# Fused post-norm and pre-norm: cross and gained sums moved to separate PSUM banks, vector-engine reduction chain and scaling loop reordered

A Trainium2 kernel in raw Bass, reviewed for correctness before it was run.

## The reference

~~~python
import math
import jax
import jax.numpy as jnp
from jax import lax
import numpy as np
D_MODEL = 1024
BATCH = 1
SEQ = 512
DEPTH = 2
GRID_W = 64
CTX_LEN = 256
F32 = jnp.float32
EPS = 1e-6
NEG = -1e30
N_MOD = 9
FFN_RESIDUAL = 0.5
D_FF = 256 * math.ceil(8 * D_MODEL / 3 / 256)
HEAD_DIM = 64
A_Q_HEADS = D_MODEL // (2 * HEAD_DIM)
A_KV_HEADS = max(1, A_Q_HEADS // 4)
WINDOW = 128
BLOCK = 128
ROPE_BASE = 10000.0
R_DIM = 64
R_HEADS = D_MODEL // (2 * R_DIM)
R_CHUNK = 128
R_MIN_EXP = 5.0
A_Q_W = A_Q_HEADS * HEAD_DIM
A_KV_W = A_KV_HEADS * HEAD_DIM
R_W = R_HEADS * R_DIM
Q_WIDTHS = (A_Q_W, R_W, R_W)
KV_WIDTHS = (A_KV_W, A_KV_W, R_W, R_W)
Q_SIDE = sum(Q_WIDTHS)
IN_W = Q_SIDE + sum(KV_WIDTHS)
MIX_W = A_Q_W + R_W
HY_EMB = 33
HY_ORDER = 64
HY_SHORT = 3
HY_MAX_DECAY = math.log(1e-2) / 0.3
HY_MIN_DECAY = math.log(1e-2) / 1.5
N_EVEN = (DEPTH + 1) // 2
N_ODD = DEPTH // 2
kernel_name = 'hybrid_swa_retention_hyena_prefix_dit'
def rmsnorm(x, g):
    xf = x.astype(F32)
    y = xf * lax.rsqrt(jnp.mean(xf * xf, -1, keepdims=True) + EPS)
    return (y * g.astype(F32)).astype(x.dtype)
def adaln_in(x, g, m, i):
    return rmsnorm(x, g) * (1.0 + m[:, :, 3 * i + 1]) + m[:, :, 3 * i]
def adaln_out(x, y, g, m, i, w):
    return x + w * m[:, :, 3 * i + 2] * rmsnorm(y, g)
def swiglu(h, w_gate, w_up, w_down):
    return (jax.nn.silu(h @ w_gate) * (h @ w_up)) @ w_down
def macaron_half(s, m, i, g_pre, g_post, w_gate, w_up, w_down):
    h = adaln_in(s, g_pre, m, i)
    return adaln_out(s, swiglu(h, w_gate, w_up, w_down), g_post, m, i, FFN_RESIDUAL)
def split_cols(z, widths):
    idx = np.cumsum(widths)[:-1].tolist()
    return jnp.split(z, idx, axis=-1)
def heads(a, d):
    return a.reshape(a.shape[0], a.shape[1], -1, d)
def axial_rope(L):
    n_rows = L // GRID_W
    row = jnp.repeat(jnp.arange(n_rows, dtype=F32), GRID_W)
    col = jnp.tile(jnp.arange(GRID_W, dtype=F32), n_rows)
    nf = HEAD_DIM // 4
    inv = ROPE_BASE ** (-jnp.arange(nf, dtype=F32) / nf)
    ang = jnp.concatenate([row[:, None] * inv, col[:, None] * inv], -1)
    return jnp.cos(ang), jnp.sin(ang)
def line_rope(L, d):
    inv = ROPE_BASE ** (-jnp.linspace(0.0, 1.0, d // 2, dtype=F32))
    ang = jnp.arange(L, dtype=F32)[:, None] * inv
    return jnp.cos(ang), jnp.sin(ang)
def apply_rope(x, cos, sin):
    half = x.shape[-1] // 2
    x1, x2 = x[..., :half], x[..., half:]
    c, s = cos[None, :, None], sin[None, :, None]
    return jnp.concatenate([x1 * c - x2 * s, x1 * s + x2 * c], -1).astype(x.dtype)
def window_attention(q, k, v, kc, vc, sink):
    Bn, L, Hq, dh = q.shape
    G = k.shape[2]
    R = Hq // G
    nb = L // BLOCK
    T = BLOCK
    qb = q.reshape(Bn, nb, T, G, R, dh)
    pad = ((0, 0), (T, T), (0, 0), (0, 0))
    kp = jnp.pad(k, pad).reshape(Bn, nb + 2, T, G, dh)
    vp = jnp.pad(v, pad).reshape(Bn, nb + 2, T, G, dh)
    kb = jnp.concatenate([kp[:, :-2], kp[:, 1:-1], kp[:, 2:]], axis=2)
    vb = jnp.concatenate([vp[:, :-2], vp[:, 1:-1], vp[:, 2:]], axis=2)
    qi = jnp.arange(T)[:, None]
    kj = jnp.arange(3 * T)[None, :]
    kpos = jnp.arange(nb)[:, None, None] * T - T + kj
    valid = (jnp.abs(kj - T - qi) <= WINDOW)[None] & (kpos >= 0) & (kpos < L)
    scale = HEAD_DIM ** -0.5
    s_loc = jnp.einsum('bnqgrd,bnkgd->bngrqk', qb, kb).astype(F32) * scale
    s_loc = jnp.where(valid[None, :, None, None], s_loc, NEG)
    s_ctx = jnp.einsum('bnqgrd,bcgd->bngrqc', qb, kc).astype(F32) * scale
    s_sink = jnp.broadcast_to(sink.astype(F32).reshape(G, R)[None, None, :, :, None, None],
                              s_loc.shape[:-1] + (1,))
    p = jax.nn.softmax(jnp.concatenate([s_loc, s_ctx, s_sink], -1), axis=-1).astype(v.dtype)
    o = (jnp.einsum('bngrqk,bnkgd->bnqgrd', p[..., :3 * T], vb)
         + jnp.einsum('bngrqc,bcgd->bnqgrd', p[..., 3 * T:-1], vc))
    return o.reshape(Bn, L, Hq * dh)
def context_attention(qc, kc, vc, sink):
    Bn, C, Hq, dh = qc.shape
    G = kc.shape[2]
    R = Hq // G
    qg = qc.reshape(Bn, C, G, R, dh)
    s = jnp.einsum('bqgrd,bkgd->bgrqk', qg, kc).astype(F32) * HEAD_DIM ** -0.5
    s_sink = jnp.broadcast_to(sink.astype(F32).reshape(G, R)[None, :, :, None, None], s.shape[:-1] + (1,))
    p = jax.nn.softmax(jnp.concatenate([s, s_sink], -1), axis=-1)[..., :-1].astype(vc.dtype)
    return jnp.einsum('bgrqk,bkgd->bqgrd', p, vc).reshape(Bn, C, Hq * dh)
def retention_chunks(q, k, v, log_g, s0):
    Bn, L, H, _ = q.shape
    dv = v.shape[-1]
    n = L // R_CHUNK
    T = R_CHUNK
    idx = jnp.arange(T, dtype=F32)
    diff = idx[:, None] - idx[None, :]
    d_in = jnp.where(diff[None] >= 0, jnp.exp(jnp.maximum(diff, 0.0)[None] * log_g[:, None, None]), 0.0)
    d_q = jnp.exp((idx + 1.0)[None, :] * log_g[:, None])
    d_k = jnp.exp((T - 1.0 - idx)[None, :] * log_g[:, None])
    d_c = jnp.exp(T * log_g)
    def to_chunks(a):
        return a.astype(F32).reshape(Bn, n, T, H, -1).transpose(1, 0, 3, 2, 4)
    def step(S, inp):
        qi, ki, vi = inp
        att = jnp.einsum('bhtd,bhsd->bhts', qi, ki) * d_in
        o = (jnp.einsum('bhts,bhse->bhte', att, vi)
             + jnp.einsum('bhtd,bhde->bhte', qi, S) * d_q[None, :, :, None])
        S = S * d_c[None, :, None, None] + jnp.einsum('bhsd,bhse->bhde', ki * d_k[None, :, :, None], vi)
        return S, o
    S, o = lax.scan(step, s0, (to_chunks(q), to_chunks(k), to_chunks(v)))
    return o.transpose(1, 0, 3, 2, 4).reshape(Bn, L, H, dv), S
def retention_final_state(k, v, log_g):
    L = k.shape[1]
    w = jnp.exp((L - 1.0 - jnp.arange(L, dtype=F32))[:, None] * log_g[None, :])
    return jnp.einsum('bthd,bthe,th->bhde', k.astype(F32), v.astype(F32), w)
def retention_out(o, g):
    o = o * lax.rsqrt(jnp.mean(o * o, -1, keepdims=True) + EPS)
    return o.reshape(o.shape[0], o.shape[1], -1).astype(g.dtype) * jax.nn.silu(g)
def even_mixer(h, hc, w_in, sink, decay_logit, w_out, rope_a, rope_r, ctx_full):
    lg_f = jax.nn.log_sigmoid(decay_logit[0].astype(F32))
    lg_b = jax.nn.log_sigmoid(decay_logit[1].astype(F32))
    z = h @ w_in
    aq, rq, rg = split_cols(z[..., :Q_SIDE], Q_WIDTHS)
    ak, av, rk, rv = split_cols(z[..., Q_SIDE:], KV_WIDTHS)
    aq = apply_rope(heads(aq, HEAD_DIM), *rope_a)
    ak = apply_rope(heads(ak, HEAD_DIM), *rope_a)
    av = heads(av, HEAD_DIM)
    rq = apply_rope(heads(rq, R_DIM), *rope_r)
    rk = apply_rope(heads(rk, R_DIM), *rope_r) * R_DIM ** -0.5
    rv = heads(rv, R_DIM)
    if ctx_full:
        zc = hc @ w_in
        aqc, rqc, rgc = split_cols(zc[..., :Q_SIDE], Q_WIDTHS)
        akc, avc, rkc, rvc = split_cols(zc[..., Q_SIDE:], KV_WIDTHS)
    else:
        akc, avc, rkc, rvc = split_cols(hc @ w_in[:, Q_SIDE:], KV_WIDTHS)
    akc, avc = heads(akc, HEAD_DIM), heads(avc, HEAD_DIM)
    rkc, rvc = heads(rkc, R_DIM) * R_DIM ** -0.5, heads(rvc, R_DIM)
    if ctx_full:
        aqc, rqc = heads(aqc, HEAD_DIM), heads(rqc, R_DIM)
        zero = jnp.zeros((hc.shape[0], R_HEADS, R_DIM, R_DIM), F32)
        oc_f, s_f = retention_chunks(rqc, rkc, rvc, lg_f, zero)
        oc_b, s_b = retention_chunks(rqc[:, ::-1], rkc[:, ::-1], rvc[:, ::-1], lg_b, zero)
        yc = jnp.concatenate([context_attention(aqc, akc, avc, sink),
                              retention_out(oc_f + oc_b[:, ::-1], rgc)], -1) @ w_out
    else:
        s_f = retention_final_state(rkc, rvc, lg_f)
        s_b = retention_final_state(rkc[:, ::-1], rvc[:, ::-1], lg_b)
        yc = None
    o_f, _ = retention_chunks(rq, rk, rv, lg_f, s_f)
    o_b, _ = retention_chunks(rq[:, ::-1], rk[:, ::-1], rv[:, ::-1], lg_b, s_b)
    a = window_attention(aq, ak, av, akc, avc, sink)
    y = jnp.concatenate([a, retention_out(o_f + o_b[:, ::-1], rg)], -1) @ w_out
    return y, yc
def hyena_filter(L, f0, fb0, f1, fb1, f2, fb2, f3, freq):
    t = jnp.linspace(0.0, 1.0, L, dtype=F32)[:, None]
    bands = (HY_EMB - 1) // 2
    w = 2.0 * math.pi * jnp.arange(L, dtype=F32)[:, None] / L
    f = jnp.linspace(1e-4, bands - 1, bands, dtype=F32)[None]
    z = jnp.concatenate([t, jnp.cos(f * w), -jnp.sin(f * w)], -1)
    fr = freq.astype(F32)
    a = jnp.sin(fr * (z @ f0.astype(F32) + fb0.astype(F32)))
    a = jnp.sin(fr * (a @ f1.astype(F32) + fb1.astype(F32)))
    a = jnp.sin(fr * (a @ f2.astype(F32) + fb2.astype(F32)))
    k = (a @ f3.astype(F32)).reshape(L, 2, D_MODEL)
    deltas = jnp.abs(jnp.linspace(HY_MIN_DECAY, HY_MAX_DECAY, D_MODEL, dtype=F32))
    k = k * jnp.exp(-t * deltas)[:, None, :]
    return k[:, 0], k[:, 1]
def bidir_fftconv(u, k_f, k_b, bias):
    L = u.shape[1]
    k = jnp.concatenate([k_f, jnp.zeros_like(k_f[:1]), k_b[:0:-1]], 0)
    uf = jnp.fft.rfft(u.astype(F32), n=2 * L, axis=1)
    kf = jnp.fft.rfft(k, n=2 * L, axis=0)
    y = jnp.fft.irfft(uf * kf[None], n=2 * L, axis=1)[:, :L]
    return (y + u.astype(F32) * bias.astype(F32)).astype(u.dtype)
def short_conv(z, w, b):
    L = z.shape[1]
    half = HY_SHORT // 2
    zp = jnp.pad(z, ((0, 0), (half, half), (0, 0)))
    return sum(zp[:, i:i + L] * w[i] for i in range(HY_SHORT)) + b
def hyena_mixer(h, w_in, b_in, w_sh, b_sh, f0, fb0, f1, fb1, f2, fb2, f3, freq, bias, w_out):
    L = h.shape[1]
    z = short_conv(h @ w_in + b_in, w_sh, b_sh)
    x0, x1, v = jnp.split(z, 3, axis=-1)
    k_f, k_b = hyena_filter(L, f0, fb0, f1, fb1, f2, fb2, f3, freq)
    y = x0 * bidir_fftconv(v * x1, k_f, k_b, bias)
    return y @ w_out
def setup_inputs(seed: int = 0) -> dict:
    key = jax.random.key(seed)
    ks = iter(jax.random.split(key, 32))
    D = D_MODEL
    def nrm(shape, s):
        return jax.random.normal(next(ks), shape, F32) * s
    expo = jnp.arange(R_HEADS, dtype=F32) + R_MIN_EXP
    decay0 = jnp.log(2.0 ** expo - 1.0)
    return {
        'x': nrm((BATCH, SEQ, D), 1.0),
        'c': nrm((BATCH, D), 1.0),
        'ctx': nrm((BATCH, CTX_LEN, D), 1.0),
        'c_ctx': nrm((D,), 1.0),
        'w_mod': nrm((DEPTH, D, N_MOD * D), 0.5 * D ** -0.5),
        'b_mod': nrm((DEPTH, N_MOD * D), 0.02),
        'norm_pre': 1.0 + nrm((DEPTH, 3, D), 0.02),
        'norm_post': 1.0 + nrm((DEPTH, 3, D), 0.02),
        'ffn_gate': nrm((DEPTH, 2, D, D_FF), D ** -0.5),
        'ffn_up': nrm((DEPTH, 2, D, D_FF), D ** -0.5),
        'ffn_down': nrm((DEPTH, 2, D_FF, D), D_FF ** -0.5),
        'mix_w_in': nrm((N_EVEN, D, IN_W), D ** -0.5),
        'attn_sink': nrm((N_EVEN, A_Q_HEADS), 0.5),
        'ret_decay': decay0 + nrm((N_EVEN, 2, R_HEADS), 0.1),
        'mix_w_out': nrm((N_EVEN, MIX_W, D), MIX_W ** -0.5),
        'hy_w_in': nrm((N_ODD, D, 3 * D), D ** -0.5),
        'hy_b_in': nrm((N_ODD, 3 * D), 0.02),
        'hy_short_w': nrm((N_ODD, HY_SHORT, 3 * D), HY_SHORT ** -0.5),
        'hy_short_b': nrm((N_ODD, 3 * D), 0.02),
        'hy_f0': nrm((N_ODD, HY_EMB, HY_ORDER), HY_EMB ** -0.5),
        'hy_fb0': nrm((N_ODD, HY_ORDER), 0.1),
        'hy_f1': nrm((N_ODD, HY_ORDER, HY_ORDER), HY_ORDER ** -0.5),
        'hy_fb1': nrm((N_ODD, HY_ORDER), 0.1),
        'hy_f2': nrm((N_ODD, HY_ORDER, HY_ORDER), HY_ORDER ** -0.5),
        'hy_fb2': nrm((N_ODD, HY_ORDER), 0.1),
        'hy_f3': nrm((N_ODD, HY_ORDER, 2 * D), 0.05 * HY_ORDER ** -0.5),
        'hy_freq': 1.0 + nrm((N_ODD, HY_ORDER), 0.02),
        'hy_bias': nrm((N_ODD, D), 1.0),
        'hy_w_out': nrm((N_ODD, D, D), D ** -0.5),
    }
def reference(x, c, ctx, c_ctx, w_mod, b_mod, norm_pre, norm_post, ffn_gate, ffn_up, ffn_down,
              mix_w_in, attn_sink, ret_decay, mix_w_out, hy_w_in, hy_b_in, hy_short_w, hy_short_b,
              hy_f0, hy_fb0, hy_f1, hy_fb1, hy_f2, hy_fb2, hy_f3, hy_freq, hy_bias, hy_w_out):
    Bn, L, D = x.shape
    rope_a = axial_rope(L)
    rope_r = line_rope(L, R_DIM)
    sc = jax.nn.silu(c)
    scc = jax.nn.silu(c_ctx)[None]
    last_reader = DEPTH - 1 if (DEPTH - 1) % 2 == 0 else DEPTH - 2
    for l in range(DEPTH):
        ctx_live = l <= last_reader
        ctx_full = l < last_reader
        m = (sc @ w_mod[l] + b_mod[l]).reshape(Bn, 1, N_MOD, D)
        mc = (scc @ w_mod[l] + b_mod[l]).reshape(1, 1, N_MOD, D)
        x = macaron_half(x, m, 0, norm_pre[l, 0], norm_post[l, 0], ffn_gate[l, 0], ffn_up[l, 0], ffn_down[l, 0])
        if ctx_live:
            ctx = macaron_half(ctx, mc, 0, norm_pre[l, 0], norm_post[l, 0],
                               ffn_gate[l, 0], ffn_up[l, 0], ffn_down[l, 0])
        h = adaln_in(x, norm_pre[l, 1], m, 1)
        hc = adaln_in(ctx, norm_pre[l, 1], mc, 1) if ctx_live else None
        if l % 2 == 0:
            e = l // 2
            y, yc = even_mixer(h, hc, mix_w_in[e], attn_sink[e], ret_decay[e], mix_w_out[e],
                               rope_a, rope_r, ctx_full)
        else:
            o = l // 2
            hp = (hy_w_in[o], hy_b_in[o], hy_short_w[o], hy_short_b[o], hy_f0[o], hy_fb0[o], hy_f1[o],
                  hy_fb1[o], hy_f2[o], hy_fb2[o], hy_f3[o], hy_freq[o], hy_bias[o], hy_w_out[o])
            y = hyena_mixer(h, *hp)
            yc = hyena_mixer(hc, *hp) if ctx_full else None
        x = adaln_out(x, y, norm_post[l, 1], m, 1, 1.0)
        x = macaron_half(x, m, 2, norm_pre[l, 2], norm_post[l, 2], ffn_gate[l, 1], ffn_up[l, 1], ffn_down[l, 1])
        if ctx_full:
            ctx = adaln_out(ctx, yc, norm_post[l, 1], mc, 1, 1.0)
            ctx = macaron_half(ctx, mc, 2, norm_pre[l, 2], norm_post[l, 2],
                               ffn_gate[l, 1], ffn_up[l, 1], ffn_down[l, 1])
    return x
_drawn_inputs = setup_inputs
def setup_inputs(seed=0):
    import zlib
    import numpy as np
    out = dict(_drawn_inputs(seed))
    spreads = {}
    factors = {'norm_pre': 3.172,
     'norm_post': 5.307,
     'attn_sink': 64.0,
     'hy_b_in': 6.024,
     'hy_short_b': 5.597,
     'hy_fb0': 4.56,
     'hy_fb1': 4.791,
     'hy_fb2': 2.941,
     'hy_freq': 8.0}
    for name, (base, spread) in spreads.items():
        noise = np.random.default_rng([zlib.crc32(name.encode()), seed]).standard_normal(out[name].shape)
        drawn = base * np.exp(spread * noise) if base else spread * noise
        out[name] = jnp.asarray(drawn.astype(out[name].dtype))
    for name, factor in factors.items():
        out[name] = (out[name] * factor).astype(out[name].dtype)
    return out
~~~

## The kernel before

This version passed the check below.

Parts that the change does not touch are left out, as marked.

~~~python
from contextlib import ExitStack
import math
import numpy as np
import concourse.bass as bass
from concourse import mybir
F32 = mybir.dt.float32
F32R = mybir.dt.float32r
ALU = mybir.AluOpType
ACT = mybir.ActivationFunctionType
AX = mybir.AxisListType
P = 128
D = 1024
KT = D // P
SEQ = 512
CTX = 256
ALL = SEQ + CTX
D_FF = 2816
FT = D_FF // P
HALF_TILES = (12, 10)
HEAD = 64
HEADS = 8
EPS = 1e-6
NEG = -1e30
QK_SCALE = HEAD ** -0.5
RING = 4
BANKS = 4
IN_TILES = 22
MASK_W = 3 * P
HB = 256
POS_TILES = 8
HID = 64
EMB = 33
PAIRS = 8
PARTS = 12
NMOD = 9
SHIFT, SCALE, GATE = range(3)
MODS_FOR = {(0, 0, SCALE): 2, (0, 0, GATE): 12, (0, 1, SCALE): 12, (0, 1, GATE): 12, (0, 2, SCALE): 12, (0, 2, GATE): 12,
            (1, 0, SCALE): 16, (1, 0, GATE): 21, (1, 1, SCALE): 21, (1, 1, GATE): 21, (1, 2, SCALE): 21, (1, 2, GATE): 21}
AK, AV, AQ, RV, RK, RQ, RG = [12], [13], [0, 1, 2, 3], [18, 19, 20, 21], [14, 15, 16, 17], [4, 5, 6, 7], [8, 9, 10, 11]
FIRST = RQ[:3] + RG[:1] + AQ + AK + AV
ORDER = FIRST + RQ[3:] + RK + RV + RG[1:]
WITH_CTX = AK + AV + RV + RK
ROTATED = [t for t in FIRST if t in AK + AQ + RQ]
FIRST_CTX = FIRST.index(AK[0])
FIRST_SPLITS = [()] + [(n + 3,) for n in range(1, len(FIRST) - 1)] + [()]
KEY_TILES = ALL // P
PAIRS_QK = HEADS // 2 * (SEQ // P)
CHUNKS = SEQ // P
# ... lines 49 to 53 left out
SLOTS = make_slots()
LAST_SLOT = {t: s for s, (_, ts, _) in enumerate(SLOTS) for t in ts}
FIRST_SLOT = {t: s for s, (_, ts, _) in reversed(list(enumerate(SLOTS))) for t in ts}
SLOT_START = {s: t for t, s in FIRST_SLOT.items()}
PARTIAL = [s for s, (_, ts, _) in enumerate(SLOTS) if LAST_SLOT[ts[-1]] > s]
ROT_SLOTS = [s for s, (kind, _, _) in enumerate(SLOTS) if kind == "rot"]
VAL_SLOTS = [s for s, (kind, _, _) in enumerate(SLOTS) if kind in ("val", "val_ctx")]
COPY_SLOTS = [s for s, (kind, _, _) in enumerate(SLOTS) if kind != "rot"]
ALL_ROT, ALL_VAL = len(ROTATED) + len(ROT_SLOTS), 1 + len(VAL_SLOTS)
HC_DONE = len(PARTIAL)
TURN_AT = [5, 6, 7, 8, 10, 12, 14, 16]
FORWARD_AT = {9: (0, 0), 10: (0, 1), 17: (1, 0), 18: (1, 1)}
BACK_AT = {20: 0, 21: 1}
STEPS = 28
OLD_STEPS = 12
SUMS_READY = (15, 19, 23, 27)
COUNTED = STEPS - len(SUMS_READY)
PRODUCTS_BY = [0] * 10 + [4, 12, 15, 18, 20, 22, 25, 28, 31, 39, 42, 50, 53, 56]
GATES_AT = {22: (0, 1), 23: (2, 3)}
HALF = KT // 2
HY_TILES = 7 * KT
# ... lines 75 to 113 left out
def build(nc, io):
# ... lines 115 to 148 left out
    with ExitStack() as ctx:
        def sb(name, shape, dt=F32):
            return ctx.enter_context(nc.sbuf_tensor(name, shape, dt))
        def sem(name):
            return ctx.enter_context(nc.semaphore(name))
        with ExitStack() as r:
            taper = r.enter_context(nc.sbuf_tensor("taper", [P, 4, 2, 512], F32))
            pos = r.enter_context(nc.sbuf_tensor("pos", [P, 512], F32))
            hid_w = r.enter_context(nc.sbuf_tensor("hid_w", [P, 3, P], F32))
            hid = r.enter_context(nc.sbuf_tensor("hid", [P, 512], F32))
            hid_arg_t = r.enter_context(nc.sbuf_tensor("hid_arg_t", [P, 512], F32))
            turns = r.enter_context(nc.sbuf_tensor("turns", [P, 512], F32))
            c_wide = r.enter_context(nc.sbuf_tensor("c_wide", [P, KT, 32], F32))
            bias_row = r.enter_context(nc.sbuf_tensor("bias_row", [P, D], F32))
        with ExitStack() as r:
            h_hi = r.enter_context(nc.sbuf_tensor("h_hi", [P, KT, SEQ], F32R))
            h_lo = r.enter_context(nc.sbuf_tensor("h_lo", [P, KT, SEQ], F32R))
# ... lines 166 to 169 left out
        with ExitStack() as r:
            w_hi = r.enter_context(nc.sbuf_tensor("w_hi", [P, RING, 1024], F32R))
        spare_hi = sb("spare_hi", [P, RING, 1024])
        with ExitStack() as r:
            w_lo = r.enter_context(nc.sbuf_tensor("w_lo", [P, RING, 1024], F32R))
# ... lines 175 to 190 left out
        rms = sb("rms", [P, 4])
        rinv = sb("rinv", [P, 4])
        full = sb("full", [P, 2, SEQ])
        rinv_wide = full[:, 0, :].rearrange("p (t c) -> p t c", t=4)
# ... lines 195 to 202 left out
        small = sb("small", [P, 6, 4])
        kept_ms, rms2, rinv2 = small[:, 0, :], small[:, 1, :], small[:, 2, :]
        filt_dram = nc.dram_tensor("filt_dram", (2, P, 3, 4, 512), F32).ap()
        scopes = []
# ... lines 207 to 211 left out
        def rb(name, shape, dt=F32):
            return scopes[-1].enter_context(nc.sbuf_tensor(name, shape, dt))
# ... lines 214 to 285 left out
                       [(spectrum0[:, 1, 0:2, :], spectrum0[:, 1, 2:4, :]), (spectrum0[:, 0, 0:2, :], spectrum0[:, 0, 2:4, :]), (full[:], prod[:])]]
        psum = ctx.enter_context(nc.psum_tensor("psum", [P, 8, 512], F32))
        DOWN_BANK, STAT, RBC, MODP, MODT = (4, 3), 4, 5, 6, 7
        SUM_W = 64
        def sums_in(bank, tiles, col=0):
            return psum[:, bank, col * SUM_W:(col + tiles) * SUM_W].rearrange("p (t w) -> p t w", w=SUM_W)[:, :, 0]
        CTX_STAT, CTX_RBC = 6, 7
        ctx_wide = mod_row[:].rearrange("p (t c) -> p t c", t=2)
        raw_landed = [sem(f"raw_landed{i}") for i in range(RING)]
        hi_split, lo_split, block_done, result_read = map(sem, ("hi_split", "lo_split", "block_done", "result_read"))
        silu_ready, act_hi_ready, act_ready = map(sem, ("silu_ready", "act_hi_ready", "act_ready"))
        mod_landed = [sem(f"mod_landed{i}") for i in range(RING)]
        mod_used, mod_row_ready, mod_turned, mod_ready = map(
            sem, ("mod_used", "mod_row_ready", "mod_turned", "mod_ready"))
        loaded, zeroed, c_ready = sem("loaded"), sem("zeroed"), sem("c_ready")
        c_row_again = sem("c_row_again")
        c_row_loaded, c_ctx_row_loaded = sem("c_row_loaded"), sem("c_ctx_row_loaded")
        c_loaded, x_loaded, ctx_loaded = sem("c_loaded"), sem("x_loaded"), sem("ctx_loaded")
        square_ready, square_used = sem("square_ready"), sem("square_used")
        stat_ready, rms_ready, rinv_ready, wide_ready, rbc_ready = map(
            sem, ("stat_ready", "rms_ready", "rinv_ready", "wide_ready", "rbc_ready"))
        norm_ready, full_ready, h_hi_ready, h_ready, x_ready = map(
            sem, ("norm_ready", "full_ready", "h_hi_ready", "h_ready", "x_ready"))
        stored = sem("stored")
        gain_ready, gain_sums, gained_ready, gain_summed = map(sem, ("gain_ready", "gain_sums", "gained_ready", "gain_summed"))
        ms_kept, rinv2_ready = sem("ms_kept"), sem("rinv2_ready")
        ms_ready, rms2_ready, wide2_ready, rbc2_ready = map(sem, ("ms_ready", "rms2_ready", "wide2_ready", "rbc2_ready"))
        GAIN_OPS, GAIN_STAT, RBC2 = 20, 6, 7
        wide2 = full[:, 1, :].rearrange("p (t c) -> p t c", t=4)
        def gain_buffers(s):
            if s.cols == 1024:
                b = [spare_post[:, n, :] for n in range(5)]
            else:
                b = [term[:, 0, 0:SEQ], term[:, 0, SEQ:2 * SEQ], term[:, 1, 0:SEQ], term[:, 1, SEQ:2 * SEQ], filt[:, 2, 3, :]]
            return b[0], b[1], b[2], b[3:5]
        rope_landed, ones_landed = sem("rope_landed"), sem("ones_landed")
        part_done, part_copied, banks_read = sem("part_done"), sem("part_copied"), sem("banks_read")
        att_kept, oinv_ready, ospread_ready = sem("att_kept"), sem("oinv_ready"), sem("ospread_ready")
        BANK_TURN, BANK_OWN, BANK_CTX, BANK_PROBS, BANK_PV = 2, 3, 5, 6, 7
        BANK_ROWS, BANK_CHUNK, BANKS_STATE, BANK_OUT, BANK_NORM = 0, 3, (2, 5), 6, 7
        rows_ready, rows_copied, vfb_ready, state_sums, states_ready, qfb_ready = map(
            sem, ("rows_ready", "rows_copied", "vfb_ready", "state_sums", "states_ready", "qfb_ready"))
        neg_sink = ls[:, 5, 0:HEADS]
        head_cols = head_ones[:].rearrange("p (a c) -> p a c", a=2)[:, :, 0]
        def wait_slot(eng, s):
            if s in PARTIAL:
                eng.wait_ge(part_done, PARTIAL.index(s) + 1)
            else:
                eng.wait_ge(block_done, RING + mix_in.first + ORDER.index(SLOTS[s][1][-1]) + 1)
        side_loaded, padded, dve_step = sem("side_loaded"), sem("padded"), sem("dve_step")
        z_copied, roped = sem("z_copied"), sem("roped")
        swap_landed = [sem("swap_landed0"), sem("swap_landed1")]
        v_copied, v_turned, v_ready, gate_ready = sem("v_copied"), sem("v_turned"), sem("v_ready"), sem("gate_ready")
        scores_ready, scores_read, exp_ready, probs_ready = map(sem, ("scores_ready", "scores_read", "exp_ready", "probs_ready"))
        probs_turned, probs_t_ready, pv_done = map(sem, ("probs_turned", "probs_t_ready", "pv_done"))
# ... lines 341 to 362 left out
        LOADS = 6
        block = ctx.enter_context(nc.Block())
        @block.sync
        def _(sp):
# ... lines 367 to 424 left out
            for d in range(KT):
                sp.wait_ge(x_ready, 48 + d + 1)
                sp.dma_start(io["out"][:, d], x[:, d, :]).then_inc(stored, 16)
            sp.wait_ge(stored, 16 * KT)
        @block.tensor
        def _(pe):
# ... lines 431 to 532 left out
            def down(s, T, tiles, beside=lambda i: None, bank_of_sums=None):
# ... lines 534 to 536 left out
                def step(i, last):
                    for dd in range(2):
# ... lines 539 to 541 left out
                        for half in range(2):
# ... lines 543 to 546 left out
                            if bank_of_sums and half and d:
                                if d == KT - 1:
                                    keep_busy(8)
                                pe.wait_ge(square_ready, n0 + d)
                                stat(square[:, 1 - dd, :], T, d == 1, False, bank_of_sums).then_inc(square_used, 1)
                            for t in range(per):
                                f = half * per + t
                                if dd == 0 and (f == 0 or f == tiles - 1):
                                    pe.wait_ge(act_ready, f0 + (tiles - 1 if f == 0 else tiles))
                                if s.following and last and j == 3 and t >= 3:
                                    early_sums(s, t - 3)
                                ins = three(psum[:, bank, 0:T], (slot, t * P), P, act_hi[:, f, 0:T], act_lo[:, f, 0:T],
                                            f == 0, f == tiles - 1)
                            ins.then_inc(block_done, 1)
                    beside(i)
                stepped(pe, s.blocks // 4, step, s.unrolled)
                at["p"] += s.blocks // 2
            def stat(src, T, first, last, bank, col=0):
                for t in range(T // P):
                    out = psum[:, bank, (col + t) * SUM_W:(col + t + 1) * SUM_W]
                    ins = pe.matmul(out, src[:, t * P:t * P + P], ones[:, 0:SUM_W],
                                    start=first and t == 0, stop=last and t == T // P - 1)
                return ins
            def keep_busy(n):
                pe.wait_ge(result_read, at["p"] + 1)
                for _ in range(n):
                    pe.matmul(psum[:, at["p"] % 4, 0:P], ident[:, :], ident[:, :], start=True, stop=True)
            def early_sums(s, part):
                sum2, sum3, _, _ = gain_buffers(s)
                if part == 0:
                    pe.wait_ge(square_used, KT * at["norm"] + KT - 1)
                    stat(sumsq, SEQ, True, False, STAT)
                elif part == 1:
                    pe.wait_ge(gain_sums, GAIN_OPS * at["fused"] + GAIN_OPS - 1)
                    stat(sum2, SEQ, True, False, GAIN_STAT)
                else:
                    stat(sum3, SEQ, False, False, GAIN_STAT, 4)
            def fused_norm(s):
                n, f = at["norm"], at["fused"]
                _, _, cross, gained = gain_buffers(s)
                early_sums(s, 2)
                keep_busy(4)
                pe.wait_ge(square_ready, KT * n + KT)
                stat(square[:, 1, :], SEQ, False, True, STAT).then_inc(square_used, 1)
                pe.wait_ge(gain_sums, GAIN_OPS * f + GAIN_OPS)
                stat(cross, SEQ, False, False, GAIN_STAT)
                pe.wait_ge(gained_ready, KT * f + KT)
                stat(gained[1], SEQ, False, True, GAIN_STAT, 4).then_inc(gain_summed, 1)
                norm_spread(SEQ)
                keep_busy(4)
                pe.wait_ge(wide2_ready, f + 1)
                for t in range(SEQ // P):
                    ins = pe.matmul(psum[:, RBC2, t * P:t * P + P], wide2[:, t, :], ident[:, :], start=True, stop=True)
                ins.then_inc(rbc2_ready, 1)
                keep_busy(7)
                at["fused"] += 1
            def norm_sums(T, own, bank=STAT):
                n = at["norm"]
                added = KT - own
                if added:
                    pe.wait_ge(square_used, KT * n + added)
                    ins = stat(sumsq, T, True, not own, bank)
                    if not own:
                        ins.then_inc(stat_ready, 1)
                for d in range(added, KT):
                    pe.wait_ge(square_ready, KT * n + d + 1)
                    stat(square[:, d % 2, :], T, d == 0, d == KT - 1, bank).then_inc(square_used, 1)
            def norm_spread(T, bank=RBC, wide=rinv_wide):
                pe.wait_ge(wide_ready, at["norm"] + 1)
                for t in range(T // P):
                    ins = pe.matmul(psum[:, bank, t * P:t * P + P], wide[:, t, :], ident[:, :], start=True, stop=True)
                ins.then_inc(rbc_ready, 1)
                at["norm"] += 1
            def norm(T, own):
                norm_sums(T, own)
# ... lines 622 to 693 left out
            def mixer_first():
                at["h"] += 2 * KT
                for n, tile in enumerate(FIRST):
# ... lines 697 to 708 left out
                    if n == 0:
                        pe.wait_ge(square_ready, KT * at["norm"] + KT)
                        stat(square[:, 1, :], CTX, False, True, CTX_STAT).then_inc(square_used, 1)
                    if n == 5:
                        norm_sums(CTX, 0, CTX_STAT)
# ... lines 714 to 1034 left out
        def _(act):
# ... lines 1036 to 1073 left out
            def warm_root():
                act.activation(warm[:, :], eps[:, :], ACT.Sqrt)
            def gained(s, d, gain):
                _, sum3, _, slots = gain_buffers(s)
                f = at["fused"]
                if d == 0:
                    act.wait_ge(gain_ready, f + 1)
                if d >= 3:
                    act.wait_ge(gain_sums, GAIN_OPS * f + 1 + 3 * (d - 2))
                act.activation(slots[d % 2] if d else sum3, y[:, d, :], ACT.Square,
                               scale=gain[:, d:d + 1]).then_inc(gained_ready, 1)
            def fused_norm(s):
                f = at["fused"]
                norm(SEQ)
                act.wait_ge(ms_ready, f + 1)
                act.activation(rms2, kept_ms, ACT.Sqrt).then_inc(rms2_ready, 1)
                at["fused"] += 1
            def far_ahead(s, d):
# ... lines 1092 to 1119 left out
            def square_x(src, T, base, tiles=range(KT)):
                n0 = KT * at["norm"]
                for d in tiles:
                    if base is not None:
                        act.wait_ge(x_ready, base + d + 1)
                    if n0 + d >= 2:
                        act.wait_ge(square_used, n0 + d - 1)
                    act.activation(square[:, d % 2, 0:T], src[:, d, 0:T], ACT.Square).then_inc(square_ready, 1)
            def norm(T, added=False, bank=STAT):
                n = at["norm"]
                if added:
                    at["stat"] += 1
                    act.wait_ge(stat_ready, at["stat"])
                else:
                    act.wait_ge(square_used, KT * (n + 1))
# ... lines 1135 to 1150 left out
            def first_ffns():
# ... lines 1152 to 1169 left out
                def square_out(i, j):
                    d = 2 * i + j - 1
                    if 0 <= d < KT:
                        act.wait_ge(x_ready, d + 1)
                        act.activation(y[:, d, :], x[:, d, :], ACT.Square).then_inc(square_ready, 1)
                gate_up(sc[0], CTX, square_out)
# ... lines 1176 to 1238 left out
            def mixer_first():
# ... lines 1240 to 1242 left out
                def square_ctx(tiles):
                    for d in tiles:
                        act.wait_ge(x_ready, xr + d + 1)
                        act.activation(y[:, d, CTX:SEQ], cx[:, d, :], ACT.Square).then_inc(square_ready, 1)
                def ctx_in(tiles):
# ... lines 1248 to 1497 left out
        def _(dve):
            at = {"p": 0, "f": 0, "norm": 0, "xr": 0, "pre": 0, "step": 0, "z": 3, "fused": 0}
            pending = None
            dve.memset(ones[:, :], 1.0).then_inc(zeroed, 1)
# ... lines 1502 to 1584 left out
            def gain_pre(layer, i):
                dve.wait_ge(mod_ready, MODS_FOR[layer, i, SCALE])
                for who in range(2 if (layer, i) < (0, 2) else 1):
                    ins = dve.scalar_tensor_tensor(gain_in[:, layer, i, who, :], mod[:, layer, 3 * i + SCALE, who, :], 1.0,
                                                   g_pre[:, layer, i, :], ALU.add, ALU.mult)
                ins.then_inc(dve_step, 1)
            def gain_post(layer, i, w):
                dve.wait_ge(mod_ready, MODS_FOR[layer, i, GATE])
                for who in range(2 if (layer, i) < (0, 1) else 1):
                    ins = dve.scalar_tensor_tensor(gain_out[:, layer, i, who, :], mod[:, layer, 3 * i + GATE, who, :], w,
                                                   g_post[:, layer, i, :], ALU.mult, ALU.mult)
                ins.then_inc(dve_step, 1)
            def hidden(layer):
                two_pi = 2.0 * math.pi
# ... lines 1599 to 1635 left out
                at["p"] += s.blocks
                at["f"] += s.blocks // 2
                pending = s.mods if s.mods and s.mods.after + s.mods.steps == s.blocks // 4 else None
            def add_square(n, T, d):
                dve.wait_ge(square_ready, n + 1)
                dve.wait_ge(square_used, n)
                if d == 0:
                    dve.tensor_copy(sumsq[:, 0:T], square[:, 0, 0:T]).then_inc(square_used, 1)
                    return
                dve.tensor_tensor(sumsq[:, 0:T], sumsq[:, 0:T], square[:, d % 2, 0:T], ALU.add).then_inc(square_used, 1)
            def gained(s, d, gain):
                sum2, sum3, cross, slots = gain_buffers(s)
                g0 = GAIN_OPS * at["fused"]
                dve.scalar_tensor_tensor(cross if d else sum2, y[:, d, :], gain[:, d:d + 1], x[:, d, :],
                                         ALU.mult, ALU.mult).then_inc(gain_sums, 1)
                if 0 < d < KT - 1:
                    dve.wait_ge(gained_ready, KT * at["fused"] + d + 1)
                    if d > 1:
                        dve.wait_ge(gain_sums, g0 + 3 * d - 2)
                    dve.tensor_tensor(sum3, sum3, slots[d % 2], ALU.add).then_inc(gain_sums, 1)
                    dve.wait_ge(gain_sums, g0 + 3 * d - 1)
                    dve.tensor_tensor(sum2, sum2, cross, ALU.add).then_inc(gain_sums, 1)
            def fused_norm(s, gain, layer, i):
                n, f, s0, xr, c0 = at["norm"], at["fused"], at["step"], at["xr"], KT * at["pre"]
                t0, t1, t2 = small[:, 3, :], small[:, 4, :], small[:, 5, :]
                split_lo(s.following.first + 3, 0, 1024)
                norm_root(SEQ)
                dve.wait_ge(gain_summed, f + 1)
                seq(dve.tensor_tensor(t0, sums_in(GAIN_STAT, 4, 4), rinv[:, :], ALU.mult))
                seq(dve.scalar_tensor_tensor(t1, sums_in(GAIN_STAT, 4), 2.0, t0, ALU.mult, ALU.add))
                seq(dve.scalar_tensor_tensor(t2, t1, 1.0 / D, rinv[:, :], ALU.mult, ALU.mult))
                dve.tensor_tensor(kept_ms, kept_ms, t2, ALU.add).then_inc(ms_ready, 1)
                s0 = at["step"]
                def scaled(d):
                    dve.tensor_tensor(square[:, d % 2, :], y[:, d, :], psum[:, RBC, :], ALU.mult).then_inc(dve_step, 1)
                dve.wait_ge(rms2_ready, f + 1)
                dve.reciprocal(rinv2, rms2).then_inc(rinv2_ready, 1)
                dve.wait_ge(rinv2_ready, f + 1)
                dve.tensor_copy(wide2, rinv2.unsqueeze(2).to_broadcast([P, 4, P])).then_inc(wide2_ready, 1)
                dve.wait_ge(rbc_ready, n + 1)
                scaled(0)
                for d in range(KT):
                    dve.wait_ge(dve_step, s0 + d + 1)
                    dve.scalar_tensor_tensor(x[:, d, :], square[:, d % 2, :], gain[:, d:d + 1], x[:, d, :],
                                             ALU.mult, ALU.add).then_inc(x_ready, 1)
                    if d + 1 < KT:
                        if d:
                            dve.wait_ge(x_ready, xr + d)
                        scaled(d + 1)
                    if d == 0:
                        dve.wait_ge(rbc2_ready, f + 1)
                    dve.wait_ge(x_ready, xr + d + 1)
                    dve.tensor_tensor(prod[:, d % 2, :], x[:, d, :], psum[:, RBC2, :], ALU.mult).then_inc(norm_ready, 1)
                    if d:
                        low(d - 1, c0)
                low(KT - 1, c0)
                at["step"] += KT
                at["xr"] += KT
                at["pre"] += 1
                at["fused"] += 1
            def low(e, c0):
                dve.wait_ge(h_hi_ready, c0 + e + 1)
                dve.wait_ge(full_ready, c0 + e + 1)
                dve.tensor_tensor(h_lo[:, e, :], full[:, e % 2, :], h_hi[:, e, :].bitcast(F32), ALU.subtract).then_inc(h_ready, 1)
            def far_ahead(s, d):
                for b in range(s.first + 2 * d + 4, s.first + 2 * d + 6):
                    split_lo(b, 0, cols_of(b))
            def down(s, T, final, beside=lambda i, j: None, gain=None, middle=lambda: None, far=False):
                nonlocal pending
                b0, p0, n0 = s.first, at["p"], KT * at["norm"]
                if final and not far:
                    dve.memset(sumsq[:, 0:T], 0.0).then_inc(zeroed, 1)
                    at["z"] = at["z"] + 1
                    dve.wait_ge(zeroed, at["z"])
                def step(i, last):
                    for dd in range(2):
                        if not far or (i, dd) == (0, 0):
                            ahead(s, i, 2 * dd + 2, last)
                            ahead(s, i, 2 * dd + 3, last)
                        if s.following and last and dd == 1:
                            split_lo(s.following.first + 2, 0, 1024)
# ... lines 1717 to 1722 left out
                        else:
# ... lines 1724 to 1733 left out
                            if s.following:
                                dve.wait_ge(result_read, BANKS + p0 + 2 * i + dd + 1)
                                gained(s, 2 * i + dd, gain)
                            if s.following and (i, dd) == (2, 0):
                                middle()
# ... lines 1739 to 1745 left out
            def norm_root(T, wide=rinv_wide):
                n = at["norm"]
                nt = T // P
                dve.wait_ge(rms_ready, n + 1)
                dve.reciprocal(rinv[:, 0:nt], rms[:, 0:nt]).then_inc(rinv_ready, 1)
                dve.wait_ge(rinv_ready, n + 1)
                dve.tensor_copy(wide[:, 0:nt, :], rinv[:, 0:nt].unsqueeze(2).to_broadcast([P, nt, P])).then_inc(wide_ready, 1)
                at["norm"] += 1
            def norm(T):
# ... lines 1755 to 1776 left out
            def adaln_out(dst, T, layer, i, who):
                s0, xr = at["step"], at["xr"]
                hold = [full[:, 0, 0:T], full[:, 1, 0:T], prod[:, 0, 0:T]]
                for d in range(KT + 1):
                    if d < KT:
                        if d >= 3:
                            dve.wait_ge(x_ready, xr + d - 2)
                        dve.tensor_tensor(hold[d % 3], y[:, d, 0:T], psum[:, RBC, 0:T], ALU.mult).then_inc(dve_step, 1)
                    if d:
                        e = d - 1
                        dve.wait_ge(dve_step, s0 + e + 1)
                        dve.scalar_tensor_tensor(dst[:, e, 0:T], hold[e % 3],
                                                 gain_out[:, layer, i, who, e:e + 1], dst[:, e, 0:T],
                                                 ALU.mult, ALU.add).then_inc(x_ready, 1)
                at["step"] += KT
                at["xr"] += KT
            def gains(post, pre):
                if post:
# ... lines 1795 to 1797 left out
                if pre:
                    gain_pre(*pre)
                    at["step"] += 1
                dve.wait_ge(dve_step, at["step"])
            def ffn(ss, T, layer, i, who, src, pre=None):
                gate_up(ss[0], T)
# ... lines 1804 to 1816 left out
                at["step"] += 1
                dve.wait_ge(dve_step, at["step"])
                adaln_out(src, T, layer, i, who)
            def add_kept(n, d, T, src):
# ... lines 1821 to 1826 left out
            def post_tile(dst, T, who, d, bank):
                seq(dve.tensor_tensor(y[:, d, 0:T], y[:, d, 0:T], psum[:, bank, 0:T], ALU.mult))
                dve.scalar_tensor_tensor(dst[:, d, 0:T], y[:, d, 0:T], gain_out[:, 0, 0, who, d:d + 1], dst[:, d, 0:T],
                                         ALU.mult, ALU.add).then_inc(x_ready, 1)
            def first_ffns():
                sx, sc = ffns[0:2]
# ... lines 1833 to 1854 left out
                at["step"] += 2
                dve.wait_ge(dve_step, at["step"])
                n0, n1 = KT * at["norm"], at["norm"]
                def x_out(i, j):
# ... lines 1859 to 1865 left out
                gate_up(sc[0], CTX, x_out)
                at["xr"] += KT
                norm_root(SEQ)
                dve.tensor_tensor(kept_ms, rms[:, :], rms[:, :], ALU.mult).then_inc(ms_kept, 1)
                n2 = at["norm"]
                def keep_rinv(i, dd):
# ... lines 1872 to 1883 left out
            def seq(ins):
                ins.then_inc(dve_step, 1)
                at["step"] += 1
                dve.wait_ge(dve_step, at["step"])
            hidden(0)
            hidden(1)
# ... lines 1890 to 1909 left out
            at["step"] += 1
            dve.wait_ge(dve_step, at["step"])
            dve.wait_ge(rbc_ready, 1)
            def beside(d):
# ... lines 1914 to 1946 left out
            def rotate(tile, r):
# ... lines 1948 to 1950 left out
                if r:
                    dve.wait_ge(roped, r)
                dve.tensor_tensor(prod[:, r % 2, :], full[:, r % 2, :], rope[:, 0, :], ALU.mult).then_inc(dve_step, 1)
                at["step"] += 1
                dve.wait_ge(swap_landed[r % 2], 64 * (r // 2 + 1))
# ... lines 1956 to 2057 left out
            def zone_of():
# ... lines 2059 to 2061 left out
                held = vfb0[:].rearrange("p j a d c -> p (j a d c)")[:, 0:HEADS * P].rearrange("p (h n) -> p h n", h=HEADS)
                dve.tensor_tensor(zone[:], ramp, wide(log_decay[:, 0:HEADS]), ALU.mult).then_inc(dve_step, 1)
                at["step"] += 1
                seq(dve.tensor_tensor(held, ramp, wide(log_decay[:, HEADS:2 * HEADS]), ALU.mult))
# ... lines 2066 to 2111 left out
            def retention():
# ... lines 2113 to 2134 left out
                def chain(t):
# ... lines 2136 to 2143 left out
                    for d in range(2):
                        c = 0 if d == 0 else CHUNKS - 1
                        dve.tensor_scalar(states[:, d, c, :], term_of(orders[d][0], d), pair_decay[:, 1, d, t:t + 1], None,
                                          ALU.mult).then_inc(dve_step, 1)
                    at["step"] += 2
                    for d in range(2):
                        c = 0 if d == 0 else CHUNKS - 1
                        dve.wait_ge(dve_step, at["step"] - 1 + d)
                        dve.tensor_tensor(states[:, d, c, :], states[:, d, c, :], term_of(orders[d][1], d),
                                          ALU.add).then_inc(states_ready, 1)
# ... lines 2154 to 2242 left out
            def hyena():
                def product(n):
# ... lines 2245 to 2255 left out
                    if j == 0:
                        if step == 0:
                            dve.tensor_tensor(y_re, f_re, u_re, ALU.mult).then_inc(product_step, 1)
                        elif step == 1:
                            if i:
                                dve.wait_ge(product_step, counted(k - 2))
                            elif c:
                                dve.wait_ge(yf_ready, 4)
                            dve.tensor_tensor(t0, f_im, u_im, ALU.mult).then_inc(product_step, 1)
                        elif step == 2:
                            if i:
                                dve.wait_ge(uf_ready, 8 * c + 8)
                            dve.tensor_tensor(y_im, f_re, u_im, ALU.mult).then_inc(product_step, 1)
                        elif step == 3:
                            if i:
                                dve.wait_ge(product_step, counted(k - 3))
                            dve.tensor_tensor(t1, f_im, u_re, ALU.mult).then_inc(product_step, 1)
                        elif step == 4:
                            dve.wait_ge(product_step, counted(k - 2))
                            dve.tensor_tensor(y_re, y_re, t0, ALU.subtract).then_inc(product_step, 1)
                        else:
                            dve.wait_ge(product_step, counted(k - 1))
                            dve.tensor_tensor(y_im, y_im, t1, ALU.add).then_inc(product_step, 1)
                    else:
                        if step == 0:
                            if i == 0:
                                dve.wait_ge(product_step, counted(OLD_STEPS))
                            else:
                                dve.wait_ge(product_step, counted(k - 1))
                            dve.tensor_tensor(t0, f_re, u_re, ALU.mult).then_inc(product_step, 1)
                        elif step == 1:
                            if i:
                                dve.wait_ge(yf_ready, 4 * c + 2 * i)
                            dve.tensor_tensor(t1, f_im, u_im, ALU.mult).then_inc(product_step, 1)
                        elif step == 2:
                            dve.wait_ge(product_step, counted(k - 1))
                            dve.tensor_tensor(y_re, y_re, t0, ALU.add).then_inc(product_step, 1)
                        elif step == 3:
                            dve.wait_ge(product_step, counted(k))
                            dve.tensor_tensor(y_re, y_re, t1, ALU.subtract).then_inc(yf_ready, 1)
                        elif step == 4:
                            dve.tensor_tensor(t0, f_re, u_im, ALU.mult).then_inc(product_step, 1)
                        elif step == 5:
                            dve.wait_ge(yf_ready, 4 * c + 2 * i + 1)
                            dve.tensor_tensor(t1, f_im, u_re, ALU.mult).then_inc(product_step, 1)
                        elif step == 6:
                            dve.wait_ge(product_step, counted(k - 1))
                            dve.tensor_tensor(y_im, y_im, t0, ALU.add).then_inc(product_step, 1)
                        else:
                            dve.wait_ge(product_step, counted(k))
                            dve.tensor_tensor(y_im, y_im, t1, ALU.add).then_inc(yf_ready, 1)
                def gate(d):
                    dve.wait_ge(back_ready, d + 1)
# ... lines 2309 to 2345 left out
        def _(pool):
# ... lines 2347 to 2382 left out
            pool.dma_start(c_row[:], io["c_rows"][0]).then_inc(c_row_again, 16)
            pool.wait_ge(x_ready, 24)
            load_mods(12, 1, 0, NMOD)
            pool.wait_ge(mod_used, RING + 21 * KT)
            pool.wait_ge(block_done, RING + hy_in.first)
            pool.wait_ge(x_ready, 40)
            pool.dma_start(hy_cols[:, 0, :], io["hy_b_in"]).then_inc(side_loaded, 16)
            pool.dma_start(hy_cols[:, 1:4, :], io["hy_short_w"]).then_inc(side_loaded, 16)
# ... lines 2391 to 2407 left out
def constants():
# ... lines 2409 to 2420 left out
    for n, ang in enumerate((ang_a, ang_r)):
        rope[:, 2 * n] = np.tile(np.cos(ang).T, (4, 1))
        rope[:, 2 * n + 1] = np.tile(np.sin(ang).T, (4, 1)) * np.where(np.arange(P) % HEAD < half, -1.0, 1.0)[:, None]
# ... lines 2424 to 2435 left out
    L = SEQ
# ... lines 2437 to 2463 left out
def tiles(w):
    K, M = w.shape
# ... lines 2466 to 2468 left out
def layout(inp):
# ... lines 2470 to 2506 left out
    o["hy_fb"] = np.tile(np.stack([a["hy_fb0"][0], a["hy_fb1"][0], a["hy_fb2"][0], a["hy_freq"][0]], -1), (2, 1))
    o.update(constants())
    return {k: np.ascontiguousarray(v) for k, v in o.items()}
def kernel(**inputs):
# ... lines 2511 to 2514 left out
    io = {k: nc.dram_tensor(f"in_{k}", v.shape, mybir.dt.from_np(v.dtype), kind="ExternalInput").ap()
          for k, v in arrays.items()}
    io["out"] = nc.dram_tensor("out", (P, KT, SEQ), F32, kind="ExternalOutput").ap()
# ... lines 2518 to 2522 left out
~~~

## The change

The change shortens the serial chain in the fused normalisation, where the mean square of the updated residual is derived from sums taken before the update. The cross sum gets bank 6 and its own semaphore `cross_summed`, so VectorE can fold it into `kept_ms` while TensorE is still summing the squared gained terms in bank 7. The factor `rinv * rinv / D` is prepared ahead, which leaves one multiply and one add after `gain_summed`. The second `scaled` step also moves behind the first `prod`, so that the first pre-norm tile leaves sooner.

~~~diff
--- before.py
+++ after.py
@@ -309,9 +309,10 @@
         stored = sem("stored")
         gain_ready, gain_sums, gained_ready, gain_summed = map(sem, ("gain_ready", "gain_sums", "gained_ready", "gain_summed"))
         ms_kept, rinv2_ready = sem("ms_kept"), sem("rinv2_ready")
         ms_ready, rms2_ready, wide2_ready, rbc2_ready = map(sem, ("ms_ready", "rms2_ready", "wide2_ready", "rbc2_ready"))
-        GAIN_OPS, GAIN_STAT, RBC2 = 20, 6, 7
+        cross_summed = sem("cross_summed")
+        GAIN_OPS, GAIN_STAT, CROSS_STAT, RBC2 = 20, 7, 6, 7
         wide2 = full[:, 1, :].rearrange("p (t c) -> p t c", t=4)
         def gain_buffers(s):
             if s.cols == 1024:
                 b = [spare_post[:, n, :] for n in range(5)]
@@ -577,22 +578,22 @@
                     pe.wait_ge(square_used, KT * at["norm"] + KT - 1)
                     stat(sumsq, SEQ, True, False, STAT)
                 elif part == 1:
                     pe.wait_ge(gain_sums, GAIN_OPS * at["fused"] + GAIN_OPS - 1)
-                    stat(sum2, SEQ, True, False, GAIN_STAT)
+                    stat(sum2, SEQ, True, False, CROSS_STAT)
                 else:
-                    stat(sum3, SEQ, False, False, GAIN_STAT, 4)
+                    stat(sum3, SEQ, True, False, GAIN_STAT)
             def fused_norm(s):
                 n, f = at["norm"], at["fused"]
                 _, _, cross, gained = gain_buffers(s)
                 early_sums(s, 2)
                 keep_busy(4)
+                pe.wait_ge(gain_sums, GAIN_OPS * f + GAIN_OPS)
+                stat(cross, SEQ, False, True, CROSS_STAT).then_inc(cross_summed, 1)
                 pe.wait_ge(square_ready, KT * n + KT)
                 stat(square[:, 1, :], SEQ, False, True, STAT).then_inc(square_used, 1)
-                pe.wait_ge(gain_sums, GAIN_OPS * f + GAIN_OPS)
-                stat(cross, SEQ, False, False, GAIN_STAT)
                 pe.wait_ge(gained_ready, KT * f + KT)
-                stat(gained[1], SEQ, False, True, GAIN_STAT, 4).then_inc(gain_summed, 1)
+                stat(gained[1], SEQ, False, True, GAIN_STAT).then_inc(gain_summed, 1)
                 norm_spread(SEQ)
                 keep_busy(4)
                 pe.wait_ge(wide2_ready, f + 1)
                 for t in range(SEQ // P):
@@ -1659,12 +1660,16 @@
                 n, f, s0, xr, c0 = at["norm"], at["fused"], at["step"], at["xr"], KT * at["pre"]
                 t0, t1, t2 = small[:, 3, :], small[:, 4, :], small[:, 5, :]
                 split_lo(s.following.first + 3, 0, 1024)
                 norm_root(SEQ)
+                dve.wait_ge(cross_summed, f + 1)
+                dve.scalar_tensor_tensor(t0, sums_in(CROSS_STAT, 4), 2.0 / D, rinv[:, :], ALU.mult, ALU.mult).then_inc(dve_step, 1)
+                at["step"] += 1
+                seq(dve.scalar_tensor_tensor(t1, rinv[:, :], 1.0 / D, rinv[:, :], ALU.mult, ALU.mult))
+                dve.tensor_tensor(kept_ms, kept_ms, t0, ALU.add).then_inc(dve_step, 1)
+                at["step"] += 1
                 dve.wait_ge(gain_summed, f + 1)
-                seq(dve.tensor_tensor(t0, sums_in(GAIN_STAT, 4, 4), rinv[:, :], ALU.mult))
-                seq(dve.scalar_tensor_tensor(t1, sums_in(GAIN_STAT, 4), 2.0, t0, ALU.mult, ALU.add))
-                seq(dve.scalar_tensor_tensor(t2, t1, 1.0 / D, rinv[:, :], ALU.mult, ALU.mult))
+                seq(dve.tensor_tensor(t2, sums_in(GAIN_STAT, 4), t1, ALU.mult))
                 dve.tensor_tensor(kept_ms, kept_ms, t2, ALU.add).then_inc(ms_ready, 1)
                 s0 = at["step"]
                 def scaled(d):
                     dve.tensor_tensor(square[:, d % 2, :], y[:, d, :], psum[:, RBC, :], ALU.mult).then_inc(dve_step, 1)
@@ -1677,16 +1682,17 @@
                 for d in range(KT):
                     dve.wait_ge(dve_step, s0 + d + 1)
                     dve.scalar_tensor_tensor(x[:, d, :], square[:, d % 2, :], gain[:, d:d + 1], x[:, d, :],
                                              ALU.mult, ALU.add).then_inc(x_ready, 1)
-                    if d + 1 < KT:
-                        if d:
-                            dve.wait_ge(x_ready, xr + d)
+                    if 0 < d and d + 1 < KT:
+                        dve.wait_ge(x_ready, xr + d)
                         scaled(d + 1)
                     if d == 0:
                         dve.wait_ge(rbc2_ready, f + 1)
                     dve.wait_ge(x_ready, xr + d + 1)
                     dve.tensor_tensor(prod[:, d % 2, :], x[:, d, :], psum[:, RBC2, :], ALU.mult).then_inc(norm_ready, 1)
+                    if d == 0:
+                        scaled(1)
                     if d:
                         low(d - 1, c0)
                 low(KT - 1, c0)
                 at["step"] += KT
~~~

## The check

The check is the build for the chip, then a run in the instruction-level simulator with its race detector on. The run must end, and the outputs must be finite and agree with the reference within bounds. The ways it can end:

A. it passes
B. a data race: two accesses to the same memory (SBUF, PSUM or DRAM) that nothing orders, a PSUM bank conflict among them
C. a semaphore race: a wait that different increments can meet, or an increment or clear that is not ordered with a wait and can change what the wait sees
D. deadlock or hang: instructions wait on each other for ever, whether the build finds the cycle, the simulator stops, or the run times out
E. NaN or inf turns up in an output or on the way
F. wrong values: finite, but they differ from the reference by more than the check allows
G. a read of memory that was never written or still holds another tile's data, or an access out of bounds
H. the build refuses the kernel: no space, an operand or instruction that the hardware rules do not allow, or a check of the builder such as low-precision accumulation
I. the chip stops the program with an error

## The review, before the run

**PSUM bank 7: `GAIN_STAT` and `RBC2` share it.** This place deserves the least trust.

- Within one trip, TensorE writes sum3 and `gained[1]`, then increments `gain_summed`. VectorE reads the bank in `seq(dve.tensor_tensor(t2, sums_in(GAIN_STAT, 4), t1, ALU.mult))`.
- TensorE overwrites the bank only after `pe.wait_ge(wide2_ready, f + 1)`. The chain from read to overwrite is t2 complete (the `seq` wait), `ms_ready`, `rms2_ready`, `rinv2_ready`, `wide2_ready`. The overwrite is ordered behind the read.
- sum3 now enters bank 7 earlier than `RBC2` used to, so earlier users matter, among them `MODT`, `BANK_PV`, `BANK_NORM` and `CTX_RBC`.
- Part 1 of `early_sums` has already waited for `gain_sums` at 20f + 19, which is VectorE's d = 6 work. `middle()` runs before that, at (2, 0). If it holds `gain_pre`, as seems likely, it waits on `mod_ready` (16 or 21), which closes the `MODT` reads.
- Mixer and hyena readers must finish before their activations reach the output projection. The previous trip's `RBC2` readers precede `h_ready`.
- The remaining risk is an omitted `beside` that turns modulation rows very late in a fused down stage.

**PSUM bank 6: `CROSS_STAT`.** sum2 lands here at the same point as before. `cross` adds with start False and then increments `cross_summed`. VectorE waits `f + 1`. TensorE next writes banks 4, 7, 5, 0–3 and 7, so nothing meets the read of t0.

**Start flags.** The old sum3 used start False and relied on sum2's start in the shared bank. It now has its own bank and `stat(sum3, SEQ, True, False, GAIN_STAT)`. Only t = 0 starts; t = 1 to 3 fall on cleared bits and overwrite. `gained[1]` and `cross` accumulate on written columns 0 to 3. The Trainium skill's PSUM page describes this rule: the first matmul clears the bits of the whole bank, and later ones add only where a bit is set.

**`gain_sums` count.** d = 0 gives 1, d = 1 to 6 give 3 each, d = 7 gives 1, which totals 20. At 19 both sum2 and sum3 are final. At 20 `cross` holds d = 7.

**Order on TensorE.** `cross` now precedes `square[:, 1, :]`. VectorE issues its d = 7 `cross` inside `down` or `project`, before `norm_root` waits on `rms_ready`, and it needs nothing from the postponed matmul. No cycle appears. ScalarE's `gained` for d = 7 waits for 20f + 16, already met by then.

**VectorE dependencies.**
- t0 increments `dve_step` without a wait, but the `seq` on t1 waits for the full total, so both are complete before `kept_ms += t0`.
- That add also increments without a wait. The `seq` on t2 then waits for the total including it, so the second `kept_ms` add is safe.
- There are four increments and four additions to `at["step"]`; `s0` is taken afterwards.
- ScalarE reads `kept_ms` only after `ms_ready`. The previous trip's read is closed by `rms2_ready`.
- A foreign engine waiting on `dve_step` by absolute count would break, because three increments became four. No shown line does that.

**Scaling loop.** For d = 0 the order is x[0], `prod`, `scaled(1)`. For d = 1 the wait is `s0 + 2`, met exactly by `scaled(1)`. `scaled(2)` reuses `square[0]` after `x_ready` reaches xr + 1. `scaled` runs 8 times, matching `at["step"] += KT`. `square[1]` was released by TensorE before `rms_ready`. `rbc2_ready` does not depend on `scaled(1)`.

**Other reuse.** `full[:, 1, :]`, which holds `wide2`, is still protected by `rbc2_ready` before the first `prod`. The `low` pacing of `prod` is unchanged.

**Numerics.** Old: (2·S2 + S3·r)·r/D. New: 2·S2·r/D plus S3·r²/D. They are equal up to fp32 rounding.

**Operands.** Each new VectorE instruction has at most one PSUM input. The [P, 4] shapes match. Columns move from 4–7 to 0–3 consistently in writer and reader.

Chances: A 88%, B 5%, C 1%, D 2%, E 0.5%, F 2%, G 0.5%, H 0.5%, I 0.5%.

Forecast: A

## The result

The version passed the check. It also gave the right result on a Trainium2 chip.

## Which parts matter

Each of these was run through the same check:

- the change without its part at lines 589 to 594 (from `pe.wait_ge(square_ready, KT * n + KT)`) of the kernel before: deadlocked ("DeadlockException: Deadlock detected! / simulate(): machine quiescent with 61 timeline(s) still parked — deadlock: /   core 0 I-13351: parked on SemWait { wait: SyncWait { sync_type: semaphore, id: 147, ant_name: Some("ms_ready"), wait_mode: sem_ge_imm, wait_value: Some(1), wait_reg: None }, receive_overhead_ns: 8 }")
- the change without its part at lines 1663 to 1666 (from `dve.wait_ge(gain_summed, f + 1)`) of the kernel before: gave wrong values ("output 0 (1, 512, 1024): relative error 1.587e-01 (under 2e-2 is asked for); farthest at (0, 136, 95): -4.32466983795166 for 0.7989681959152222")
- the change without its part at lines 1681 to 1683 (from `if d + 1 < KT:`) of the kernel before: failed with a data race ("RaceCondition: Single-core race (core 0) / WRITE(square) without proper synchronization with prior op WRITE(square) which is DVE instruction #952, but this WRITE is only synchronized with DVE instructions through #951. / Prior Instruction I-17000 : DVE TensorTensor out=[dt.float32@square_set+512:[[1024, 128], [1, 512]]] in=[dt.float32@y_set+512:[[4096, 128], [1, 512]], dt.float32@psum_set+2560:[[4096, 128], [1, 512]]] op=AluOpType.mult  update:S[dve_step]++1")

## Why

**The two new accumulators and their readers.** The sum of `cross` goes to `CROSS_STAT` (bank 6) and the sum of squares to `GAIN_STAT` (bank 7), both in the first four column groups of `SUM_W` columns. In `fused_norm` VectorE reads the sum in bank 6 after `dve.wait_ge(cross_summed, f + 1)` and the sum in bank 7 after `dve.wait_ge(gain_summed, f + 1)`. The separate banks let VectorE read the cross sum while TensorE may still be adding `gained[1]` in the other bank. The Trainium skill's PSUM page says two engines on one bank and quadrant at once collide. Keeping both sums in one bank with the early read would have risked that (not run).

Two runs show that the TensorE and VectorE halves must change together.
- Without the TensorE part in `fused_norm` (the changed `early_sums` stayed), nothing increments `cross_summed`. ScalarE stands in `fused_norm` at `act.wait_ge(ms_ready, f + 1)` with value 1. VectorE increments `ms_ready` only after its earlier wait on `cross_summed`, which can never be met. This is a missing increment and not a cycle.
- Without the VectorE part, the old code reads `sums_in(GAIN_STAT, 4, 4)`, columns that the new sums never write, and takes the squares' sum for the cross sum. The result was finite and off by 1.587e-01.

**Start flags.** The old sum3 relied on sum2 having cleared the shared bank. In its own bank it starts with `stat(sum3, SEQ, True, False, GAIN_STAT)`. Within `stat`, only t = 0 clears the bits; the later tiles land on clear columns and overwrite. `gained[1]` and `cross` then add. Leaving sum3 at False would have added to whatever bank 7 held wherever its bits were set (not run).

**Bank 7 is also `RBC2`.** VectorE's read in `seq(dve.tensor_tensor(t2, sums_in(GAIN_STAT, 4), t1, ALU.mult))` finishes before `ms_ready`. From there `rms2_ready`, `rinv2_ready` and `wide2_ready` lead to TensorE's `pe.wait_ge(wide2_ready, f + 1)`, which stands before the overwrite.

**The `dve_step` counts.** t0 increments without a wait of its own, but `at["step"]` counts it, so the `seq` on t1 waits for both. The first add into `kept_ms` is counted too, and the `seq` on t2 covers it before the second add. An increment left out of `at["step"]` could let one of these waits pass early (not run).

**The scaling loop.** `scaled(1)` must run exactly once. The condition `if 0 < d and d + 1 < KT:` removes it from its old place at d = 0, and `if d == 0:` puts it after the first `prod`. With the old condition kept, it ran twice. The race report names a write of `square` at offset 512, from `y` at 512 and PSUM at 2560 (bank 5, `RBC`). That is `scaled(1)`, whose second copy is not ordered behind the first. In the full change the eight calls match `at["step"] += KT`, and d = 1 waits for `s0 + 2`.

**Engine order.** TensorE now sums `cross` before `square[:, 1, :]`. Its wait at 20f + 20 needs VectorE's d = 7 product, which `down` or `project` issues before `norm_root` waits on `rms_ready`, so no circle forms.

**Numbers.** Old: (2·S2 + S3·r)·r/D. New: 2·S2·r/D + S3·r²/D. They agree up to rounding.

**Not settled.** The hand-over of banks 6 and 7 from the mixer, hyena and modulation users rests partly on lines left out. The pass shows no conflict there, but the exact ordering lines cannot be named. No run tested the bank choice, the start flag or the added `scaled(1)` alone.

## On a chip

The check's race detector covers a PSUM bank conflict, but a simulator pass alone leaves open what the has_written bits held on silicon before the kernel began; the Trainium skill's PSUM page says collisions raise an error and that the bits persist between kernels. Here the start flags clear the bits before the new sums add, the semaphores shown order the reads of the new sums within a trip, and the version gave the right result on a chip.

## The review in hindsight

The forecast of A was right. Three steps decided it: the start-flag paragraph, which noticed that the old sum3 "relied on sum2's start in the shared bank"; the tally "There are four increments and four additions to `at["step"]`"; and the count that `scaled` "runs 8 times". The first two were not put to a run of their own. The third meets a run directly: with the old loop condition, `scaled(1)` ran twice and raced.

The review named bank 7 as the least trusted place. Inside a trip its chain from `gain_summed` to `wide2_ready` closes the point. For the earlier users it leaned on "If it holds `gain_pre`, as seems likely", which it marked as a guess, and it named an omitted `beside` as the remaining risk. It paired writer, semaphore and reader in its two bank paragraphs and again in "Columns move from 4–7 to 0–3 consistently"; that pairing is what two of the three partial runs broke. The runs show no error in the reasoning.

## What to carry to other kernels

When an accumulator moves to another PSUM bank or column, check the writer, the reader, the start flag and the semaphore as one unit: here the new reader without its writer deadlocked, and the new writer with the old reader gave finite wrong values. When a step is moved within a loop, count how often it runs over all trips; one copy left in the old place raced with the new one. A start=False that was sound because another sum cleared the bank needs a fresh look when that sum moves away.
